# A change to a kernel

A Trainium2 kernel in raw Bass. Each change is traced through the code before it is run; then its result is given, and at the end why.

## The inputs

From the reference program:

~~~python
D_MODEL = 1024
BATCH = 1
SEQ = 256
DEPTH = 1
N_MIXERS = 2
EPS = 1e-6
ATT_Q_HEADS = 16
ATT_KV_HEADS = 4
ATT_GROUP = ATT_Q_HEADS // ATT_KV_HEADS
ATT_HEAD_DIM = 64
WINDOW = 128
ATT_BLOCK = 128
REL_BUCKETS = 32
REL_MAX_DIST = 128
RET_HEADS = 4
RET_QK_DIM = D_MODEL // RET_HEADS
RET_V_DIM = 2 * RET_QK_DIM
RET_CHUNK = 128
ROPE_BASE = 10000.0
FFN_HIDDEN = -(-8 * D_MODEL // (3 * 256)) * 256
DEPTH_2 = 2
GRID_W = 64
CTX_LEN = 256
LN_EPS = 1e-5
HEAD_DIM = 64
N_HEADS_A = D_MODEL // (2 * HEAD_DIM)
V_DIM = 2 * HEAD_DIM
QK_W = N_HEADS_A * 2 * HEAD_DIM
V_W = N_HEADS_A * V_DIM
ATTN_OUT = V_W
ATTN_SCALE = HEAD_DIM ** -0.5
Q_BLOCK = 128
ROPE_AXIS_PAIRS = HEAD_DIM // 4
CHUNK = 128
SGU_GROUPS = 4
SGU_W = D_MODEL // 2
SGU_GC = SGU_W // SGU_GROUPS
AB_IN = 2 * QK_W + V_W + 2 * SGU_W
AB_OUT = ATTN_OUT + SGU_W
AB_SPLITS = [QK_W, 2 * QK_W, 2 * QK_W + V_W, 2 * QK_W + V_W + SGU_W]
POOL_WINDOWS = (2, 4, 8, 16)
N_POOL_GROUPS = len(POOL_WINDOWS)
P_HEADS = 8
def setup_inputs(seed=0):
    out = dict(first_inputs(seed))
    for name, value in second_inputs(seed + 1).items():
        if name != "x":
            out[name + "_2"] = value
    return out
def setup_inputs(seed=0):
    import zlib
    import numpy as np
    out = dict(_drawn_inputs(seed))
    spreads = {}
    factors = {'att_sink': 64.0,
     'mix_norm_pre': 3.535,
     'mix_norm_post': 2.702,
     'ffn_norm_post': 3.246,
     'ada_b_2': 2.995,
     'diff_lam_2': 5.476,
     'diff_norm_g_2': 23.652,
     'sgu_ln_g_2': 22.225,
     'sgu_ln_b_2': 45.488,
     'sgu_b_2': 7.431,
     'pool_scale_2': 4.878}
    for name, (base, spread) in spreads.items():
        noise = np.random.default_rng([zlib.crc32(name.encode()), seed]).standard_normal(out[name].shape)
        drawn = base * np.exp(spread * noise) if base else spread * noise
        out[name] = __import__('jax').numpy.asarray(drawn.astype(out[name].dtype))
    for name, factor in factors.items():
        out[name] = (out[name] * factor).astype(out[name].dtype)
    return out
~~~

## The kernel

This version passes the check below. Parts that the changes do not touch are left out, as marked.

~~~python
from contextlib import ExitStack
import numpy as np
import concourse.bass as bass
from concourse import mybir
F32 = mybir.dt.float32
F32R = mybir.dt.float32r
U32 = mybir.dt.uint32
I32 = mybir.dt.int32
ALU = mybir.AluOpType
ACT = mybir.ActivationFunctionType
X = mybir.AxisListType.X
D = 1024
EPS = 1e-6
LN_EPS = 1e-5
ALPHA = 4.0 ** 0.25
HID = 2816
# ... lines 17 to 24 stand in the diff
    def __init__(self, e):
        self.e, self.seen = e, {}
    def wait_ge(self, sem, value):
        if self.seen.get(id(sem), 0) < value:
            self.e.wait_ge(sem, value)
            self.seen[id(sem)] = value
def vada(m):
    return m + 1 + min(max(m - 23, 0), 8)
def quarters(n):
    return 8 if IN <= n < AO and 4 <= WIN_ORDER[n - IN] < 12 else 4
def make_plan():
    plan = []
    P = lambda *t: plan.append(t)
# ... lines 38 to 41 left out
    def ada(*ms):
        for m in ms:
            P("lda", m)
            P("ada", m)
# ... lines 46 to 61 left out
    def row(w, h, b):
        if h == 0:
            P("rowv", w)
        else:
            P("rowp", w, h - 1, b)
            P("rowa", w, h - 1, b)
# ... lines 68 to 108 left out
    for n in range(22):
# ... lines 110 to 121 left out
        if 0 <= n - 2 < 16:
            P("an", n - 2)
        if n in adas:
            ada(adas[n])
# ... lines 126 to 133 left out
        elif n == 18:
            P("mod", 2, 0)
            P("gc")
        if n < 16:
            P("as", n)
        if n >= 19:
# ... lines 140 to 149 stand in the diff
    split(FI + 1)
    at = {2 * k: 24 + k for k in range(8)} | {18: 32, 20: 33}
    for i in range(22):
        n = FI + i
        P("ldw", n + 2)
        if i < 3:
            row(1, i, 3)
        if i in at:
            ada(at[i])
        if i == 16:
            mod(3, 3)
            mod(4, 3)
        gemm(n, bank(low))
# ... lines 163 to 182 stand in the diff
    for c in range(8):
        xt(2, c, 4 + c % 4)
    split(IN + 1)
    def products():
        group, rope, pend = 0, 0, None
        for i in range(16):
            n, tile = IN + i, WIN_ORDER[i]
            for q in range(quarters(n)):
# ... lines 191 to 195 left out
                if q == 3:
                    P("evac", n, b, rope)
# ... lines 198 to 211 left out
    def step(b):
        while due:
            mod(due.pop(), b)
        m = next(steps, None)
        if m is not None:
            ada(m)
            if m in mods:
                due.append(mods[m])
    def turn_head(h, b):
        P("xp", 4, h, b)
        P("xt", 4, h, b)
        P("xl", 4, h)
# ... lines 224 to 236 left out
    for k in range(20):
        if k < 8:
            xt(3, k, k % 4)
        if k == 8:
            P("lam")
            P("gn8")
# ... lines 243 to 294 stand in the diff
        pass
    for _ in part(5):
        pass
# ... lines 298 to 300 left out
    def route(ly, t, h):
# ... lines 302 to 304 left out
        for piece in range(1, 6):
            P("rt", ly, t, h, piece)
            if piece == 5:
                ready.add((ly, t, h))
# ... lines 309 to 482 left out
class Places:
    def __init__(self, plan):
        self.at, count = {}, {}
        self.bank, self.ev, self.rs, self.rn = {}, {}, {}, {}
# ... lines 487 to 491 left out
        for kind, *a in plan:
# ... lines 493 to 498 left out
            if kind == "evac":
                n = a[0]
                if not (FI <= n < FO and (n - FI) % 2):
                    ev += 1
                self.ev[n] = ev
                if n >= IN and WIN_ORDER[n - IN] < 8:
# ... lines 505 to 509 left out
            if kind in ("xt", "gate"):
                uses += 1
                self.use[name] = uses
                if kind == "xt":
                    halves[a[1] % 2] += 1
                    self.turned_by[name] = halves[a[1] % 2]
# ... lines 516 to 522 stand in the diff
                rn += 1
                self.rn[name] = rn
            if kind in ("tt", "btp"):
# ... lines 526 to 554 left out
def build(nc, I, out):
    ctx = ExitStack()
    with ctx:
        BASE = 16512
        plan = make_plan()
        nth = Places(plan)
        where = tenants(plan)
        def at(name, kb, shape, dt=F32):
# ... lines 563 to 572 left out
        XS = at("XS", 0, [128, 2, D])
        H = at("H", 8, [128, 2, D])
        R = [at(f"R{i}", 16 + 4 * i, [128, D]) for i in range(6)]
# ... lines 576 to 578 left out
        ACC = at("ACC", 44, [128, 2048])
        junk = at("junk", 60, [128, 1024])[:, :]
# ... lines 581 to 593 left out
        ACX = at("ACX", 190, [128, 2048])
# ... lines 595 to 618 left out
        ones, one8 = sb("ones", [128, 128]), sb("one8", [128, 8])
# ... lines 620 to 622 left out
        MC = [sb(f"MC{i}", [128, 48]) for i in range(3)]
        MX = sb("MX", [128, 16])
        G1c, G2c, G2c2 = sb("G1c", [128, 16]), sb("G2c", [128, 8]), sb("G2c2", [128, 16])
        GN, tiny = sb("GN", [128, 1]), sb("tiny", [128, 1])
        SZ = sb("SZ", [128, 16])
        bs, mv = sb("bs", [128, 2, 2, 6]), sb("mv", [128, 2, 2])
        st = sb("st", [128, 64])
# ... lines 630 to 637 left out
        lam = st[:, 16:17]
        PS = ctx.enter_context(nc.psum_tensor("PS", [128, 8, 512], F32))
# ... lines 640 to 655 left out
        def yb(t):
            return PS[:, 4 + 2 * t:6 + 2 * t, :].rearrange("p a b -> p (a b)")
# ... lines 658 to 665 left out
        units = [(s2, i, t) for s2 in range(2) for i in range(4) for t in range(2)]
        order = [(t, hd) for hd in range(8) for t in range(2)]
        d_cp, d_x, d_sm, d_sm2, d_tab, d_sk, d_td, d_be = (sem("d_" + n) for n in (
            "cp", "x", "sm", "sm2", "tab", "sk", "td", "be"))
        d_ctx, d_lam, d_gn, d_r5, d_r1, d_k, d_out = (sem("d_" + n) for n in (
            "ctx", "lam", "gn", "r5", "r1", "k", "out"))
        d_slot = [sem(f"d_slot{k}") for k in range(len(WS))]
        d_gath = {k: sem(f"d_gath{k}") for k in RING}
        g_init, g_an, g_gn8 = (sem("g_" + n) for n in ("init", "an", "gn8"))
        (p_small, p_mod, p_xt, p_bias, p_part, p_y, p_as, p_at, p_ao, p_row, p_rope, p_ds, p_dt, p_do, p_gate, p_tt,
         p_pq, p_rt, p_dg, p_pi, p_band, p_grp, p_po) = (sem("p_" + n) for n in (
             "small", "mod", "xt", "bias", "part", "y", "as", "at", "ao", "row", "rope", "ds", "dt", "do", "gate",
             "tt", "pq", "rt", "dg", "pi", "band", "grp", "po"))
        p_x = sem("p_x")
        (a_cs, a_sq, a_rt, a_nm, a_hi, a_xtm, a_xth, a_ev, a_ff, a_as, a_at, a_ao, a_rv, a_row, a_lam, a_gsq, a_ds,
         a_dt, a_ob, a_tt, a_pq, a_ex, a_ge, a_cg, a_dg, a_pi, a_band, a_grp) = (sem("a_" + n) for n in (
# ... lines 682 to 692 stand in the diff
            k, n, _ = where[name]
            return WS[k], d_gath[k] if name[0] == "ga" else d_slot[k], 16 * (n + 1)
        def vacated(name):
# ... lines 696 to 717 left out
        XTS = [(H, XH, XL, G1c, MC[0]), (H, XH, XL, G2c, MC[0][:, 24:32]), (XS, XH, XL, G1c, MC[1]),
# ... lines 719 to 745 left out
        def _(e):
            w = Once(e)
            for kind, *a in plan:
# ... lines 749 to 756 left out
                elif kind in ("ldw", "lda", "ldq", "ldp"):
# ... lines 758 to 764 left out
                    elif kind == "lda":
                        m = a[0]
                        src = I["ada_w"][0] if m < 24 else I["ada_w_2"][m // 24 - 1]
# ... lines 768 to 827 left out
        def _(e):
            w = Once(e)
            for kind, *a in plan:
# ... lines 831 to 858 left out
                elif kind == "gn8":
                    w.wait_ge(v_gn, 1)
                    w.wait_ge(g_init, 4)
                    e.tensor_scalar(gn8[:, :], zero8[:, :], GN[:, 0:1], None, ALU.add).then_inc(g_gn8, 1)
# ... lines 863 to 873 left out
                        d_gath[k], 16)
        @block.scalar
        def _(e):
# ... lines 877 to 910 stand in the diff
                    z = slice(1024 * i, 1024 * i + 1024)
                    w.wait_ge(arrived, count)
                    if n >= 2:
                        w.wait_ge(p_part, n - 1)
                    act(WH[n % 2][:, z], d[:, z], ACT.Copy).then_inc(a_hi, 1)
                elif kind == "xt":
                    i, c, b = a
                    src, dh, dl, scale, bias = XTS[i]
                    u = nth.use["xt", i, c] - 1
                    z = XT[:, u % 3, :]
                    if c % 2:
                        w.wait_ge(p_xt, nth("xp", i, c))
                        if i == 4:
                            w.wait_ge(g_gn8, 1)
                        else:
                            w.wait_ge(v_g, 1 if i == 0 else 2) if i < 2 else w.wait_ge(v_s12, i - 1)
# ... lines 927 to 933 left out
                    if i == 3:
                        w.wait_ge(v_add, 4)
                    act(dh[:, c, :], z, ACT.Copy).then_inc(a_xth, 1)
                elif kind == "evac":
                    n = a[0]
                    b = a[1] if len(a) > 1 else nth.bank[n]
                    if n < IN:
                        w.wait_ge(p_part, n + 1)
                    elif quarters(n) == 8:
                        w.wait_ge(p_x, nth.dual[n])
                    else:
                        w.wait_ge(p_part, n + 1)
                    if n < WO and QKV_ORDER[n] < 4:
                        for m in range(2):
                            o = QT[:, 2 * QKV_ORDER[n] + m, :].rearrange("p (t n) -> p t n", t=2)[:, :, ::-1]
                            q = act(o, PS[:, b, m * 256:(m + 1) * 256].rearrange("p (t n) -> p t n", t=2), ACT.Copy,
                                    scale=0.125)
# ... lines 951 to 985 left out
                elif kind == "evc":
                    n, b = a
                    tile = WIN_ORDER[n - IN]
                    w.wait_ge(p_part, n + 1)
                    if tile < 8:
                        h = 2 * (tile - 4)
                        act(K2[:, h:h + 2, 0:256], two(b), ACT.Copy).then_inc(a_ev, 1)
                    else:
                        z = slice((tile - 8) * 256, (tile - 7) * 256)
                        act(V2[:, 0:2, z], two(b), ACT.Copy).then_inc(a_ev, 1)
# ... lines 996 to 1003 left out
                elif kind == "at":
# ... lines 1005 to 1008 left out
                    act(PTb[n % 2][:, :, :], PS[:, 2, :].rearrange("p (j k) -> p j k", j=4), ACT.Copy).then_inc(
                        a_at, 1)
                elif kind == "ao":
                    n = a[0]
                    s2, i, t = units[n]
                    w.wait_ge(p_ao, n + 1)
                    act(chunk(AOH, 4 * s2 + i, t), PS[:, 3, 0:128][:, ::-1], ACT.Copy).then_inc(a_ao, 1)
                elif kind == "rowv":
                    r = a[0]
                    col, dst, via, plus = ROWS[r]
                    if r < 2:
                        w.wait_ge(v_gc, 2)
# ... lines 1021 to 1027 stand in the diff
                        w.wait_ge(v_x, nth("x", 1))
                    elif r == 9:
                        w.wait_ge(v_x, nth("x", 5))
                    elif r:
                        w.wait_ge(p_row, 2 * r)
                    act(heads(via), col.unsqueeze(2).to_broadcast([128, 8, 128]), ACT.Identity,
                        bias=ones[:, 0:1] if plus else 0.0).then_inc(a_rv, 1)
                elif kind == "rowa":
                    r, q, b = a
                    w.wait_ge(p_row, 2 * r + q + 1)
                    if r == 1:
                        w.wait_ge(a_row, 2)
                    elif r == 2:
                        w.wait_ge(v_add, 2)
# ... lines 1042 to 1045 left out
                    elif r == 9:
                        w.wait_ge(v_rn, nth.rn["brn", 1])
                    act(ROWS[r][1][:, q * 512:(q + 1) * 512], PS[:, b, :], ACT.Copy).then_inc(a_row, 1)
                elif kind == "lam":
                    w.wait_ge(v_lam, 1)
                    act(st[:, 18:20], st[:, 18:20], ACT.Exp).then_inc(a_lam, 1)
                elif kind == "gn" and a[0] == 1:
                    w.wait_ge(v_gm, 1)
                    w.wait_ge(v_rope, 8)
                    for t in range(2):
                        if t:
                            w.wait_ge(a_gsq, 1)
                        act(RO[0][:, :], gv[:, t, :], ACT.Square, bias=st[:, 8 + t:9 + t],
                            accum_out=st[:, 10 + t:11 + t]).then_inc(a_gsq, 1)
                    sqrt_of(st[:, 10:12], nth.rs["gn", 1])
                elif kind == "gate":
                    g = a[0]
# ... lines 1063 to 1069 stand in the diff
                    if n < 3:
                        for s, k in y_free:
                            w.wait_ge(s, k)
# ... lines 1073 to 1097 stand in the diff
                    t = a[-1]
                    sqrt_of(mv[:, t, 1:2], nth.rs[(kind, *a)])
                elif kind in ("tt", "bte"):
                    ly, t = a if kind == "tt" else (None, a[0])
                    scale, bias = (G2c2[:, 0:8], G2c2[:, 8:16]) if kind == "tt" else (G1c, MC[2])
                    for half in range(2) if kind == "tt" else (a[1],):
# ... lines 1104 to 1106 left out
                        if kind == "tt":
                            w.wait_ge(v_sc, ly + 1)
                            if ly == 0:
                                w.wait_ge(p_part, 65)
# ... lines 1111 to 1119 left out
                elif kind == "pqe":
# ... lines 1121 to 1123 left out
                    act(PQ[:, 4 * s4 + i, lo:hi], PS[:, b, lo:hi], ACT.Copy).then_inc(a_pq, 1)
                elif kind == "rt" and a[3] == 3:
# ... lines 1126 to 1128 left out
                    act(g, g, ACT.Exp, accum_out=mg[:, 0:1]).then_inc(a_ex, 1)
                elif kind == "tail":
# ... lines 1131 to 1136 left out
                    act(CG[:, j:j + 1], CF[:, j:j + 1], ACT.Copy, scale=GT[t][:, j:j + 1]).then_inc(a_cg, 1)
# ... lines 1138 to 1155 left out
        def _(e):
            w = Once(e)
            own = Count()
            def rstd(z, n, eps, place):
                e.tensor_scalar(z, z, 1.0 / n, eps, ALU.mult, ALU.add).then_inc(v_ms, 1)
                w.wait_ge(a_rt, place)
                e.reciprocal(z, z).then_inc(v_rs, 1)
                w.wait_ge(v_rs, place)
            def res_norm(name, t, y, row):
                n = nth.rn[name]
                e.tensor_tensor(H[:, t, :], y, row[:, :], ALU.mult).then_inc(v_rb, 1)
                w.wait_ge(v_rb, n)
                if name == ("rn", 0, t):
                    w.wait_ge(p_xt, nth("xp", 2, 7))
                e.scalar_tensor_tensor(out=XS[:, t, :], in0=XS[:, t, :], scalar=ALPHA, in1=H[:, t, :],
                                       op0=ALU.mult, op1=ALU.add).then_inc(v_own, 1)
                w.wait_ge(v_own, own.up())
                e.bn_stats(bs[:, t, 0, :], XS[:, t, 0:512])
                e.bn_stats(bs[:, t, 1, :], XS[:, t, 512:1024]).then_inc(v_own, 1)
                w.wait_ge(v_own, own.up())
                e.bn_aggr(mv[:, t, :], bs[:, t, :, :]).then_inc(v_own, 1)
                w.wait_ge(v_own, own.up())
                z = mv[:, t, 1:2]
                place = nth.rs[name]
                e.tensor_scalar(z, z, LN_EPS, None, ALU.add).then_inc(v_ms, 1)
                w.wait_ge(a_rt, place)
                e.reciprocal(z, z).then_inc(v_rs, 1)
                w.wait_ge(v_rs, place)
                e.tensor_scalar(XS[:, t, :], XS[:, t, :], mv[:, t, 0:1], z, ALU.subtract, ALU.mult).then_inc(v_rn, 1)
            def affine(dst, src, grow, brow):
                e.tensor_tensor(dst, src, grow[:, :], ALU.mult).then_inc(v_own, 1)
# ... lines 1187 to 1191 left out
            for kind, *a in plan:
# ... lines 1193 to 1200 left out
                elif kind == "bias":
                    w.wait_ge(d_sk, 16)
                    e.tensor_scalar(SK[:, :], SK[:, :], -1.0, None, ALU.mult).then_inc(v_sk, 1)
                    w.wait_ge(p_bias, 1)
# ... lines 1205 to 1235 stand in the diff
                    both = 24 <= m < 32
                    w.wait_ge(arrived, count)
                    w.wait_ge(a_cs, 1)
                    for x in range(2 if both else 1):
                        dst, col = (ACX, 16) if x else (ACC, 0 if m < 24 else 8)
                        sc = CS[:, col + m % 8:col + m % 8 + 1]
                        if m % 8 == 0:
                            if m:
                                w.wait_ge(p_mod, m // 8 + (1 if m > 24 else 0))
                            if m == 24:
                                w.wait_ge(p_part, FI)
                            e.tensor_scalar(dst[:, :], d[:, :], sc, None, ALU.mult).then_inc(v_ada, 1)
                        else:
                            w.wait_ge(v_ada, vada(m - 1) - (1 - x if both else 0))
                            e.scalar_tensor_tensor(out=dst[:, :], in0=d[:, :], scalar=sc, in1=dst[:, :], op0=ALU.mult,
                                                   op1=ALU.add).then_inc(v_ada, 1)
                elif kind == "mod":
# ... lines 1253 to 1259 left out
                    e.tensor_tensor(dst, PS[:, b, 0:16], bias, ALU.add).then_inc(v_mod, 1)
# ... lines 1261 to 1266 left out
                elif kind == "g":
                    if a[0] == 1:
                        w.wait_ge(v_mod, 1)
                        e.scalar_tensor_tensor(out=G1c[:, 0:8], in0=MC[0][:, 8:16], scalar=1.0, in1=C1[:, c_mp:c_mp + 8],
                                               op0=ALU.add, op1=ALU.mult).then_inc(v_g, 1)
                    else:
                        w.wait_ge(v_mod, 3)
                        e.scalar_tensor_tensor(out=G2c[:, :], in0=MC[0][:, 32:40], scalar=1.0, in1=C1[:, c_fp:c_fp + 8],
                                               op0=ALU.add, op1=ALU.mult).then_inc(v_g, 1)
# ... lines 1276 to 1279 left out
                elif kind == "xt":
                    i, c, b = a
                    src, dh, dl, scale, bias = XTS[i]
# ... lines 1283 to 1299 left out
                elif kind == "evac":
                    n = a[0]
                    if FI <= n < FO and (n - FI) % 2:
# ... lines 1303 to 1307 left out
                        e.tensor_tensor(z[:, :], z[:, :], PS[:, b, :], ALU.mult).then_inc(v_ff, 1)
                        h = GH[:, 2 * g:2 * g + 2, :].rearrange("p a b -> p (a b)")
                        w.wait_ge(a_ff, g + 1)
                        e.tensor_tensor(GL[:, 2 * g:2 * g + 2, :].rearrange("p a b -> p (a b)"), z[:, :], h.bitcast(F32),
                                        ALU.subtract).then_inc(v_ffl, 1)
# ... lines 1313 to 1331 left out
                elif kind == "an":
# ... lines 1333 to 1335 left out
                    e.tensor_tensor(z[:, 8:10], z[:, 4:6], z[:, 6:8], ALU.add).then_inc(v_own, 1)
                    w.wait_ge(v_own, own.up())
                    e.reciprocal(z[:, 10:12], z[:, 8:10]).then_inc(v_an, 1)
                elif kind == "aol":
                    n = a[0]
                    s2, i, t = units[n]
                    w.wait_ge(a_ao, n + 1)
                    e.tensor_tensor(chunk(AOL, 4 * s2 + i, t), PS[:, 3, 0:128][:, ::-1],
                                    chunk(AOH, 4 * s2 + i, t).bitcast(F32), ALU.subtract).then_inc(v_ao, 1)
                elif kind == "gc":
                    w.wait_ge(v_mod, 2)
# ... lines 1347 to 1362 stand in the diff
                    e.tensor_tensor(lp[:, 64:128], lamb[:, 128:192], lamb[:, 192:256], ALU.mult).then_inc(v_own, 1)
                    w.wait_ge(v_own, own.up())
                    e.tensor_reduce(st[:, 18:20], lp.rearrange("p (a b) -> p a b", a=2), X, ALU.add).then_inc(v_lam, 1)
                    w.wait_ge(a_lam, 1)
                    e.tensor_tensor(lam, st[:, 19:20], st[:, 18:19], ALU.subtract).then_inc(v_own, 1)
                    w.wait_ge(v_own, own.up())
                    e.tensor_scalar(lam, lam, -0.2, None, ALU.add).then_inc(v_lam, 1)
                    w.wait_ge(v_small, 2)
                    e.tensor_scalar(GN[:, :], C2[:, c_dn:c_dn + 1], 0.8, None, ALU.mult).then_inc(v_gn, 1)
                elif kind == "rope2":
# ... lines 1373 to 1378 left out
                    e.tensor_tensor(dst, two(4), sinT.unsqueeze(1).to_broadcast([128, 2, 256]),
                                    ALU.mult).then_inc(v_rp, 1)
                    w.wait_ge(v_rp, i + 1)
                    e.tensor_tensor(dst, dst, x, ALU.add).then_inc(v_rope, 1)
                elif kind == "gn":
# ... lines 1384 to 1390 left out
                    elif i == 1:
                        m, q = st[:, 8:10], st[:, 10:12]
                        e.tensor_scalar(m, m, -1.0 / 512, None, ALU.mult).then_inc(v_gm, 1)
                        w.wait_ge(a_gsq, 2)
                        rstd(q, 512, LN_EPS, nth.rs["gn", 1])
                    else:
                        t = i - 2
                        x = gv[:, t, :]
                        e.tensor_scalar(x, x, st[:, 8 + t:9 + t], st[:, 10 + t:11 + t], ALU.add, ALU.mult).then_inc(v_own, 1)
# ... lines 1400 to 1403 left out
                        e.tensor_tensor(x, x, lnr[:, 512:1024], ALU.add).then_inc(v_gvn, 1)
                elif kind == "gate":
                    g = a[0]
                    u = nth.use["gate", g] - 1
# ... lines 1408 to 1410 left out
                    for t in range(2):
                        q = e.tensor_tensor(x[:, t * 128:(t + 1) * 128], PS[:, b, t * 128:(t + 1) * 128], bsr[:, g, :],
                                            ALU.add)
                    q.then_inc(v_gb, 1)
                    w.wait_ge(v_gb, g + 1)
# ... lines 1416 to 1422 stand in the diff
                    if n >= 3:
                        w.wait_ge(p_dt, n - 2)
                    e.tensor_reduce(z[:, 0:2], PS[:, 0:2, :], X, ALU.max, negate=True).then_inc(v_own, 1)
                    w.wait_ge(v_own, own.up())
                    e.tensor_scalar(z[:, 0:2], z[:, 0:2], 0.125, None, ALU.mult).then_inc(v_dm, 1)
                elif kind == "dn":
                    n = a[0]
                    z = st[:, 24 + 8 * (n % 3):32 + 8 * (n % 3)]
                    E0, E1 = Eb[2 * (n % 3)][:, :], Eb[2 * (n % 3) + 1][:, :]
                    w.wait_ge(a_ds, 2 * n + 2)
                    e.reciprocal(SZ[:, n:n + 1], z[:, 2:3])
                    e.reciprocal(z[:, 5:6], z[:, 3:4]).then_inc(v_own, 1)
                    w.wait_ge(v_own, own.up())
                    w.wait_ge(v_lam, 2)
                    e.scalar_tensor_tensor(out=z[:, 6:7], in0=z[:, 5:6], scalar=z[:, 2:3], in1=lam, op0=ALU.mult,
                                           op1=ALU.mult).then_inc(v_own, 1)
                    w.wait_ge(v_own, own.up())
                    e.scalar_tensor_tensor(out=E0, in0=E1, scalar=z[:, 6:7], in1=E0, op0=ALU.mult,
                                           op1=ALU.add).then_inc(v_dn, 1)
                elif kind == "hs":
# ... lines 1443 to 1445 left out
                    w.wait_ge(v_dn, 4 * p + 4)
# ... lines 1447 to 1449 left out
                    e.tensor_scalar(z, z, 1.0 / 128, LN_EPS, ALU.mult, ALU.add).then_inc(v_ms, 1)
                elif kind == "hs2":
                    p = a[0]
                    z, sz = st[:, 48 + 4 * (p % 2):52 + 4 * (p % 2)], SZ[:, 4 * p:4 * p + 4]
                    place = nth.rs["hs", p]
                    w.wait_ge(a_rt, place)
                    e.reciprocal(z, z).then_inc(v_rs, 1)
                    w.wait_ge(v_rs, place)
# ... lines 1458 to 1509 left out
                elif kind in ("tt", "bte"):
                    t = a[1] if kind == "tt" else a[0]
                    for half in range(2) if kind == "tt" else (a[1],):
                        if not nth.on_dve(kind, t, half):
                            continue
                        if kind == "tt":
                            w.wait_ge(p_tt, nth.tt_p["tt", *a, half])
                            scale, bias = G2c2[:, 0:8], G2c2[:, 8:16]
# ... lines 1518 to 1522 left out
                        else:
                            w.wait_ge(p_tt, nth.tt_p["btp", t, half])
                            scale, bias = G1c, MC[2]
# ... lines 1526 to 1557 left out
                elif kind == "rt":
                    ly, t, h, piece = a
                    place = nth("rt", ly, t, h, max(piece, 1))
# ... lines 1561 to 1642 left out
        def _(e):
            w = Once(e)
            free = {b: [] for b in range(8)}
# ... lines 1646 to 1679 left out
            def out_part(n, i, r, nk, x, q):
# ... lines 1681 to 1693 left out
                if 2 * i + 2 == nk and q == 1:
                    p.then_inc(p_y, 1)
# ... lines 1696 to 1698 left out
            def xin(i, t):
# ... lines 1700 to 1702 left out
                w.wait_ge(a_xth, nth.use["gate", i - 8])
                w.wait_ge(v_xtl, nth.use["gate", i - 8])
                return chunk(GSH, i - 8, t), chunk(GSL, i - 8, t)
            for kind, *a in plan:
# ... lines 1707 to 1717 left out
                elif kind == "bias":
# ... lines 1719 to 1721 left out
                    free[3] = [(v_bias, 1)]
                elif kind == "modp":
                    s, b = a
                    src = ACX if s == 4 else ACC
# ... lines 1726 to 1728 left out
                    for j in range(16):
                        p = e.matmul(PS[:, b, j:j + 1], src[:, j * 128:(j + 1) * 128], ones[:, 0:1],
                                     start=True, stop=True)
                    p.then_inc(p_mod, 1)
                    free[b] = [(v_mod, s + 1)]
                elif kind == "xp":
# ... lines 1735 to 1742 stand in the diff
                        w.wait_ge(d_ctx, 16)
                    else:
                        w.wait_ge(v_hs, c // 2 + 1)
                    take(b)
                    for t in range(2):
                        x = OB[c // 2 % 2][:, 2 * (c % 2) + t, :] if i == 4 else src[:, t, c * 128:(c + 1) * 128]
                        p = e.transpose(PS[:, b, t * 128:(t + 1) * 128], x, ident)
                    p.then_inc(p_xt, 1)
                    free[b] = [(a_xtm if c % 2 else v_xtm, nth.turned_by["xt", i, c])]
                elif kind == "gq":
# ... lines 1753 to 1759 left out
                    elif n < FI:
                        c = 4 * (n - WO) + 4
                        w.wait_ge(a_ao, c)
                        w.wait_ge(v_ao, c)
                        p = out_part(n, n - WO, n - WO, 8, both(AOH, AOL), q)
                    elif n < FO:
# ... lines 1766 to 1769 left out
                        half = (n - FI) % 2
                        free[b] = [(v_ff, (n - FI) // 2 + 1)] if half else [(a_ev, nth.ev[n])]
                    elif n < IN:
                        w.wait_ge(a_ff, 11)
                        w.wait_ge(v_ffl, 11)
                        p = out_part(n, n - FO, n - FO, 22, both(GH, GL), q)
                    elif n < AO:
# ... lines 1777 to 1782 left out
                            p.then_inc(p_x, 1)
                        free[b] = [(a_ev, nth.evc[n] if q > 3 else nth.ev[n])]
                    else:
# ... lines 1786 to 1794 stand in the diff
                    w.wait_ge(a_ev, nth.ev[5 if s2 else 2])
                    for j in range(2):
                        hp = slice(64 * j, 64 * j + 64)
# ... lines 1798 to 1801 left out
                    free[0], free[1] = [(v_as, 2 * n + 1)], [(v_as, 2 * n + 2)]
# ... lines 1803 to 2067 left out
~~~

## The check

Each version is built for the chip and then run in the instruction-level simulator with its race detector on. The run must end, and the outputs must be finite and agree with the reference within bounds. A version can fail by a data race, a semaphore race, a deadlock, NaN or inf, wrong values, a read of memory that it has not written, or a refusal by the build. The simulator fills memory that was never written with NaN and refuses most reads of bytes that still belong to an earlier tile. The race detector takes semaphore waits and drains, with what follows from them, as order. Queue order serves between TensorE's matmuls and transposes, except in the row-tile case below; on another engine it does not order a compute instruction's write after an earlier compute instruction's read, whatever the distance. It also counts as data races, when nothing orders them, two engines on one PSUM bank and 32-partition quadrant, reads included; two matmuls from different row tiles of one tiling mode into one bank and quadrant; and two Pool instructions in which different Q7 cores both read or both write the same 16 partitions, the cores being counted from each operand's start partition. A wait on an engine's compute instruction covers its earlier compute instructions. Most reads of SBUF or PSUM bytes last written under another tensor's name are refused, padding included.

## Change 1, to the kernel above

~~~diff
--- before.py
+++ after.py
@@ -17,8 +17,8 @@
 NEG = -1e30
 QKV, WO, FI, FO, IN, AO, END = 0, 6, 10, 32, 43, 59, 65
 QKV_ORDER = [0, 1, 4, 5, 2, 3]
-WIN_ORDER = [0, 4, 8, 1, 5, 9, 14, 2, 6, 10, 15, 3, 7, 11, 12, 13]
-AO_ORDER = [0, 1, 4, 5, 2, 3]
+WIN_ORDER = [0, 4, 8, 1, 5, 9, 2, 6, 10, 3, 7, 11, 14, 15, 12, 13]
+AO_ORDER = [0, 1, 2, 4, 5, 3]
 MOD_SLICE = [0, 1, 2, 3, 3, 4, 5, 6, 7, 8]
 RING = list(range(2, 11)) + [13, 14, 15]
 class Once:
@@ -140,10 +140,9 @@
             row(0, n - 19, 1)
     P("ldw", FI + 1)
     gemm(WO + 3)
-    P("rms", 1)
-    P("addn", 0)
-    P("rms", 2)
-    P("normed", 1)
+    P("post", 0, 0)
+    P("post", 0, 1)
+    P("pre")
     P("g", 2)
     for c in range(8):
         xt(1, c, bank(low))
@@ -163,20 +162,18 @@
         P("evac", n)
         split(n + 2)
     P("s12")
-    at = {0: 34, 1: 35, 2: 36, 3: 37, 4: 38, 5: 39, 8: 40, 9: 41}
+    at = {0: [34], 1: [35], 2: [36], 3: [37], 4: [38], 5: [39], 8: [40, 41], 9: [42]}
     for i in range(11):
         n = FO + i
         P("ldw", n + 2)
-        if i in at:
-            ada(at[i])
+        ada(*at.get(i, []))
         if i == 7:
             mod(5, 3)
         gemm(n)
         if i < 10:
             split(n + 2)
-    ada(42)
-    P("rms", 3)
-    P("addn", 1)
+    P("post", 1, 0)
+    P("post", 1, 1)
     P("ring3")
     P("ldctx")
     P("ldlam")
@@ -243,52 +240,61 @@
         if k % 5 == 4:
             step(5)
         next(g)
-    norms = {9: 0, 10: 1, 11: 2, 12: 3}
-    gates = {(13, 0): 0, (13, 4): 1, (14, 2): 2, (14, 4): 3}
-    for n in range(16):
-        for k in range(6):
-            if k == 0 and n:
-                P("dt", n - 1)
-                if n >= 4 and n % 4 == 1:
+    norms = {(14, 2): 0, (15, 0): 1, (15, 4): 2, (16, 0): 3}
+    gates = {(16, 3): 0, (16, 4): 1, (17, 1): 2, (17, 3): 3}
+    units = range(16)
+    for n in range(18):
+        for k in range(5):
+            if k == 0 and n - 2 in units:
+                P("do", n - 2)
+            elif k == 1:
+                if n in units:
+                    P("ds", n)
+                if n - 2 in units:
+                    P("dc", n - 2)
+            elif k == 2:
+                if n - 1 in units:
+                    P("dt", n - 1)
+                if n in units:
+                    P("dm", n)
+                if n > 4 and n % 4 == 1:
+                    P("hs", n // 4 - 1)
+            elif k == 3:
+                if n - 1 in units:
+                    P("da", n - 1)
+                if n in units:
+                    P("de", n)
+                if n > 4 and n % 4 == 1:
+                    P("hq", n // 4 - 1)
+                if n > 5 and n % 4 in (2, 3):
+                    turn_head(2 * ((n - 6) // 4) + n % 4 - 2, 4 if n < 14 else 3)
+            else:
+                if n in units:
+                    P("dn", n)
+                if n > 4 and n % 4 == 1:
                     P("hs2", n // 4 - 1)
-            elif k == 1:
-                P("ds", n)
-            elif k == 3 and n:
-                P("do", n - 1)
-                if n % 4 == 0:
-                    P("hs", n // 4 - 1)
-            elif k == 4:
-                P("dn", n)
-            elif k == 5:
-                if n >= 4 and n % 4 in (1, 2):
-                    turn_head(2 * (n // 4 - 1) + n % 4 - 1, 4 if n < 13 else 3)
-                if n in norms:
-                    P("gn", norms[n])
-            if k == 2 or k == 5 and n % 2:
-                step(5 if n < 13 else 2)
-            if n in (6, 7, 8) and k == 2:
+            if k == 4 or k == 0 and n % 2:
+                step(5 if n < 15 else 2)
+            if n in (6, 7, 8) and k == 4:
                 row(2, n - 6, 5)
+            if (n, k) in norms:
+                P("gn", norms[n, k])
             if (n, k) in gates:
-                P("gate", gates[n, k], 2)
-            if k < 5 or n >= 4:
-                next(g)
-    P("dt", 15)
+                P("gate", gates[n, k], k % 2)
+            if (n, k) == (17, 0):
+                P("rowv", 3)
+            if n == 17 and k in (2, 4):
+                row(3, k // 2, k // 2 - 1)
+            next(g)
+    turn_head(6, 2)
     next(g)
-    step(0)
-    P("do", 15)
-    P("hs", 3)
-    next(g)
-    P("rowv", 3)
-    row(3, 1, 0)
-    next(g)
-    row(3, 2, 1)
-    P("hs2", 3)
+    turn_head(7, 3)
     P("rowv", 4)
     next(g)
-    turn_head(6, 2)
     row(4, 1, 0)
-    turn_head(7, 3)
+    next(g)
     row(4, 2, 1)
+    next(g)
     P("fold", 0)
     P("sc", 0)
     for _ in g:
@@ -516,7 +522,7 @@
             if kind in ("xl", "gate"):
                 lows += 1
                 assert self.use[("xt", *a) if kind == "xl" else name] == lows
-            if kind in ("rms", "hs", "rn", "brn", "frn") or name == ("gn", 1):
+            if kind in ("rms", "pre", "post", "hs", "rn", "brn", "frn") or name == ("gn", 1):
                 rs += 1
                 self.rs[name] = rs
             if kind in ("rn", "brn", "frn"):
@@ -682,11 +688,11 @@
              "cs", "sq", "rt", "nm", "hi", "xtm", "xth", "ev", "ff", "as", "at", "ao", "rv", "row", "lam", "gsq",
              "ds", "dt", "ob", "tt", "pq", "ex", "ge", "cg", "dg", "pi", "band", "grp"))
         (v_own, v_small, v_ms, v_rs, v_nm, v_ada, v_mod, v_lo, v_g, v_xtm, v_xtl, v_sk, v_bias, v_as, v_am, v_ad, v_an,
-         v_ao, v_gc, v_nb, v_add, v_ff, v_ffl, v_s12, v_rp, v_rope, v_lam, v_gn, v_gm, v_gvn, v_gb, v_gx, v_dm, v_dn,
+         v_ao, v_gc, v_nb, v_adh, v_add, v_ff, v_ffl, v_s12, v_rp, v_rope, v_lam, v_gn, v_gm, v_gvn, v_gb, v_gx, v_dm, v_dn,
          v_hs, v_fold, v_sc, v_rb, v_rn, v_tt, v_r7, v_sub, v_ei, v_gt, v_h, v_x, v_cols, v_dot) = (
              sem("v_" + n) for n in (
                  "own", "small", "ms", "rs", "nm", "ada", "mod", "lo", "g", "xtm", "xtl", "sk", "bias", "as", "am",
-                 "ad", "an", "ao", "gc", "nb", "add", "ff", "ffl", "s12", "rp", "rope", "lam", "gn", "gm", "gvn",
+                 "ad", "an", "ao", "gc", "nb", "adh", "add", "ff", "ffl", "s12", "rp", "rope", "lam", "gn", "gm", "gvn",
                  "gb", "gx", "dm", "dn", "hs", "fold", "sc", "rb", "rn", "tt", "r7", "sub", "ei", "gt", "h",
                  "x", "cols", "dot"))
         def slot(*name):
@@ -877,34 +883,56 @@
             w = Once(e)
             def act(o, i, f, **kw):
                 return e.activation(o, i, f, **kw)
-            def sqrt_of(z, n):
+            def sqrt_of(z, n, scale=1.0):
                 w.wait_ge(v_ms, n)
-                act(z, z, ACT.Sqrt).then_inc(a_rt, 1)
+                act(z, z, ACT.Sqrt, scale=scale).then_inc(a_rt, 1)
             for kind, *a in plan:
                 if kind == "init":
                     w.wait_ge(v_small, 1)
                     act(CS[:, :], C1[:, 0:24], ACT.Silu).then_inc(a_cs, 1)
                 elif kind == "rms":
-                    r = a[0]
                     w.wait_ge(g_init, 2)
                     act(tiny[:, :], ones[:, 0:1], ACT.Sqrt)
-                    if r == 0:
-                        w.wait_ge(d_x, 16)
-                    elif r == 2:
-                        w.wait_ge(v_add, 2)
+                    w.wait_ge(d_x, 16)
+                    act(junk, XS[:, 0, :], ACT.Square, accum_out=st[:, 0:1]).then_inc(a_sq, 1)
+                    sqrt_of(st[:, 0:2], nth.rs["rms", 0])
+                elif kind == "normed":
+                    w.wait_ge(v_rs, nth.rs["rms", 0])
+                    act(H[:, 0, :], XS[:, 0, :], ACT.Copy, scale=st[:, 0:1]).then_inc(a_nm, 1)
+                elif kind == "post":
+                    r, t = a
+                    o, done = 56 + 4 * r + 2 * t, 1 + 7 * r + 2 * t
+                    if t == 0:
+                        act(tiny[:, :], ones[:, 0:1], ACT.Sqrt)
+                        w.wait_ge(p_y, r + 1)
                     else:
-                        w.wait_ge(p_y, r // 2 + 1)
+                        w.wait_ge(p_part, IN if r else FI)
                     if r:
-                        w.wait_ge(a_sq, r)
-                    if r == 3:
                         w.wait_ge(p_row, 4)
-                    act(junk, XS[:, 0, :] if r % 2 == 0 else yb(0), ACT.Square,
-                        accum_out=st[:, 2 * r:2 * r + 1]).then_inc(a_sq, 1)
-                    sqrt_of(st[:, 2 * r:2 * r + 2], nth.rs["rms", r])
-                elif kind == "normed":
-                    i = a[0]
-                    w.wait_ge(v_rs, nth.rs["rms", 2 * i])
-                    act(H[:, 0, :], XS[:, 0, :], ACT.Copy, scale=st[:, 4 * i:4 * i + 1]).then_inc(a_nm, 1)
+                    for i in range(2):
+                        w.wait_ge(a_sq, done + i)
+                        if i:
+                            w.wait_ge(v_nb, 4 * r + 2 * t + 1)
+                        act(junk[:, 512 * i:512 * i + 512], PS[:, 4 + 2 * t + i, :], ACT.Square,
+                            accum_out=st[:, o + i:o + i + 1]).then_inc(a_sq, 1)
+                    sqrt_of(st[:, o:o + 1], nth.rs["post", r, t], 1.0 / D)
+                elif kind == "pre":
+                    w.wait_ge(v_add, 1)
+                    w.wait_ge(a_sq, 5)
+                    act(junk, XS[:, 0, :], ACT.Square, accum_out=st[:, 2:3]).then_inc(a_sq, 1)
+                    for i in range(2):
+                        if i:
+                            w.wait_ge(v_add, 2)
+                        else:
+                            w.wait_ge(v_adh, 2)
+                        w.wait_ge(a_sq, 6 + i)
+                        act(junk[:, 512 * i:512 * i + 512], XS[:, 1, 512 * i:512 * i + 512], ACT.Square,
+                            accum_out=st[:, 3 + i:4 + i]).then_inc(a_sq, 1)
+                    sqrt_of(st[:, 2:4], nth.rs["pre",], 1.0 / D)
+                    w.wait_ge(v_rs, nth.rs["pre",])
+                    for i in range(2):
+                        z = slice(512 * i, 512 * i + 512)
+                        act(H[:, 0, z], XS[:, 0, z], ACT.Copy, scale=st[:, 2:3]).then_inc(a_nm, 1)
                 elif kind == "split":
                     n, i = a
                     d, arrived, count = slot("ldw", n)
@@ -1021,7 +1049,7 @@
                     else:
                         w.wait_ge(v_mod, 7 if r < 6 else 10)
                     if r == 1:
-                        w.wait_ge(a_sq, 3)
+                        w.wait_ge(a_sq, 8)
                     elif r == 2:
                         w.wait_ge(v_lam, 1)
                     elif r == 5:
@@ -1063,7 +1091,7 @@
                     w.wait_ge(v_gx, g + 1)
                     w.wait_ge(p_part, IN + 14)
                     act(GSH[:, g, :], XT[:, (nth.use["gate", g] - 1) % 3, :], ACT.Copy).then_inc(a_xth, 1)
-                elif kind == "ds":
+                elif kind == "de":
                     n = a[0]
                     z = st[:, 24 + 8 * (n % 3):32 + 8 * (n % 3)]
                     w.wait_ge(v_dm, n + 1)
@@ -1073,25 +1101,25 @@
                     for m in range(2):
                         act(Eb[2 * (n % 3) + m][:, :], PS[:, m, :], ACT.Exp, bias=z[:, m:m + 1],
                             scale=0.125, accum_out=z[:, 2 + m:3 + m]).then_inc(a_ds, 1)
-                elif kind == "dt":
+                elif kind == "da":
                     n = a[0]
                     w.wait_ge(p_dt, n + 1)
                     if n >= 2:
                         w.wait_ge(p_do, n - 1)
                     act(aTb[n % 2][:, :], PS[:, 2, :], ACT.Copy).then_inc(a_dt, 1)
-                elif kind == "do":
+                elif kind == "dc":
                     n = a[0]
                     w.wait_ge(p_do, n + 1)
                     if n >= 8:
                         w.wait_ge(p_xt, nth("xp", 4, 2 * (n // 4) - 3))
                     else:
-                        w.wait_ge(a_sq, 4)
+                        w.wait_ge(a_sq, 12)
                     act(OB[n // 4 % 2][:, n % 4, :], PS[:, 3, 0:128], ACT.Copy)
                     if n:
                         w.wait_ge(a_ob, n)
                     o = 48 + n % 8
                     act(DOT[:, :], PS[:, 3, 0:128], ACT.Square, accum_out=st[:, o:o + 1]).then_inc(a_ob, 1)
-                elif kind == "hs":
+                elif kind == "hq":
                     o = 48 + 4 * (a[0] % 2)
                     sqrt_of(st[:, o:o + 4], nth.rs["hs", a[0]])
                 elif kind in ("rn", "brn", "frn"):
@@ -1205,31 +1233,59 @@
                     w.wait_ge(d_tab, 32)
                     e.tensor_tensor(tabs[:, :], PS[0:16, 3, :], tabk[0:16, 512:1024], ALU.add).then_inc(v_bias, 1)
                 elif kind == "rms":
-                    r = a[0]
-                    src = XS[:, 1, :] if r % 2 == 0 else yb(1)
-                    if r == 0:
-                        w.wait_ge(d_x, 16)
-                    elif r == 2:
-                        w.wait_ge(v_add, 2)
-                    else:
-                        w.wait_ge(p_part, FI if r == 1 else IN)
-                    e.bn_stats(bs[:, 1, 0, :], src[:, 0:512])
-                    e.bn_stats(bs[:, 1, 1, :], src[:, 512:1024]).then_inc(v_own, 1)
+                    w.wait_ge(d_x, 16)
+                    e.bn_stats(bs[:, 1, 0, :], XS[:, 1, 0:512])
+                    e.bn_stats(bs[:, 1, 1, :], XS[:, 1, 512:1024]).then_inc(v_own, 1)
                     w.wait_ge(v_own, own.up())
                     e.bn_aggr(mv[:, 1, :], bs[:, 1, :, :]).then_inc(v_own, 1)
                     w.wait_ge(v_own, own.up())
-                    z = st[:, 2 * r + 1:2 * r + 2]
+                    z = st[:, 1:2]
                     e.scalar_tensor_tensor(out=z, in0=mv[:, 1, 0:1], scalar=mv[:, 1, 0:1], in1=mv[:, 1, 1:2],
                                            op0=ALU.mult, op1=ALU.add).then_inc(v_own, 1)
                     w.wait_ge(v_own, own.up())
                     e.tensor_scalar(z, z, float(D), None, ALU.mult).then_inc(v_own, 1)
                     w.wait_ge(v_own, own.up())
-                    w.wait_ge(a_sq, r + 1)
-                    rstd(st[:, 2 * r:2 * r + 2], D, EPS, nth.rs["rms", r])
+                    w.wait_ge(a_sq, 1)
+                    rstd(st[:, 0:2], D, EPS, nth.rs["rms", 0])
                 elif kind == "normed":
-                    i = a[0]
-                    w.wait_ge(v_rs, nth.rs["rms", 2 * i])
-                    e.tensor_scalar(H[:, 1, :], XS[:, 1, :], st[:, 4 * i + 1:4 * i + 2], None, ALU.mult).then_inc(v_nm, 1)
+                    w.wait_ge(v_rs, nth.rs["rms", 0])
+                    e.tensor_scalar(H[:, 1, :], XS[:, 1, :], st[:, 1:2], None, ALU.mult).then_inc(v_nm, 1)
+                elif kind == "post":
+                    r, t = a
+                    o, done, place = 56 + 4 * r + 2 * t, 1 + 7 * r + 2 * t, nth.rs["post", r, t]
+                    z = st[:, o:o + 1]
+                    if t == 0:
+                        w.wait_ge(p_y, r + 1)
+                    else:
+                        w.wait_ge(p_part, IN if r else FI)
+                    w.wait_ge(a_row, 2 + 2 * r)
+                    w.wait_ge(p_xt, nth("xp", r, 7))
+                    for i in (1, 0):
+                        c = slice(512 * i, 512 * i + 512)
+                        if i == 0:
+                            w.wait_ge(a_sq, done + 1)
+                        e.tensor_tensor(H[:, t, c], PS[:, 4 + 2 * t + i, :], R[r][:, c], ALU.mult).then_inc(v_nb, 1)
+                    w.wait_ge(a_sq, done + 2)
+                    e.tensor_scalar(z, z, st[:, o + 1:o + 2], D * EPS, ALU.add, ALU.add).then_inc(v_ms, 1)
+                    w.wait_ge(a_rt, place)
+                    e.reciprocal(z, z).then_inc(v_rs, 1)
+                    w.wait_ge(v_rs, place)
+                    w.wait_ge(v_nb, 4 * r + 2 * t + 2)
+                    for i in range(2):
+                        c = slice(512 * i, 512 * i + 512)
+                        e.scalar_tensor_tensor(out=XS[:, t, c], in0=H[:, t, c], scalar=z, in1=XS[:, t, c], op0=ALU.mult,
+                                               op1=ALU.add).then_inc(v_add if i else v_adh, 1)
+                elif kind == "pre":
+                    place = nth.rs["pre",]
+                    w.wait_ge(a_sq, 8)
+                    e.tensor_scalar(st[:, 3:4], st[:, 3:4], st[:, 4:5], D * EPS, ALU.add, ALU.add)
+                    e.tensor_scalar(st[:, 2:3], st[:, 2:3], D * EPS, None, ALU.add).then_inc(v_ms, 1)
+                    w.wait_ge(a_rt, place)
+                    e.reciprocal(st[:, 2:4], st[:, 2:4]).then_inc(v_rs, 1)
+                    w.wait_ge(v_rs, place)
+                    for i in range(2):
+                        c = slice(512 * i, 512 * i + 512)
+                        e.tensor_scalar(H[:, 1, c], XS[:, 1, c], st[:, 3:4], None, ALU.mult).then_inc(v_nm, 1)
                 elif kind == "ada":
                     m = a[0]
                     d, arrived, count = slot("lda", m)
@@ -1347,16 +1403,6 @@
                     e.tensor_tensor(MC[0][:, 16:24], MC[0][:, 16:24], C1[:, 88:96], ALU.mult).then_inc(v_gc, 1)
                     w.wait_ge(v_mod, 3)
                     e.tensor_tensor(MC[0][:, 40:48], MC[0][:, 40:48], C1[:, 96:104], ALU.mult).then_inc(v_gc, 1)
-                elif kind == "addn":
-                    r = a[0]
-                    so = 2 + 4 * r
-                    w.wait_ge(a_row, 2 + 2 * r)
-                    w.wait_ge(p_xt, nth("xp", r, 7))
-                    for t in range(2):
-                        e.scalar_tensor_tensor(out=H[:, t, :], in0=yb(t), scalar=st[:, so + t:so + t + 1],
-                                               in1=R[r][:, :], op0=ALU.mult, op1=ALU.mult).then_inc(v_nb, 1)
-                        w.wait_ge(v_nb, 2 * r + t + 1)
-                        e.tensor_tensor(XS[:, t, :], XS[:, t, :], H[:, t, :], ALU.add).then_inc(v_add, 1)
                 elif kind == "lam":
                     w.wait_ge(d_lam, 16)
                     e.tensor_tensor(lp[:, 0:64], lamb[:, 0:64], lamb[:, 64:128], ALU.mult)
@@ -1416,7 +1462,7 @@
                     w.wait_ge(a_ev, nth.ev_u[g // 2])
                     e.tensor_tensor(x, x, uT[:, g, :], ALU.mult).then_inc(v_gx, 1)
                     low(GSL[:, g, :], x, GSH[:, g, :], u)
-                elif kind == "ds":
+                elif kind == "dm":
                     n = a[0]
                     z = st[:, 24 + 8 * (n % 3):32 + 8 * (n % 3)]
                     w.wait_ge(p_ds, n + 1)
@@ -1735,8 +1781,11 @@
                     i, c, b = a
                     src = XTS[i][0]
                     if i < 2:
-                        w.wait_ge(a_nm, i + 1)
-                        w.wait_ge(v_nm, i + 1)
+                        n = i and (3 if c > 3 else 2)
+                        w.wait_ge(a_nm, n or 1)
+                        w.wait_ge(v_nm, n or 1)
+                    elif i == 2 and c < 4:
+                        w.wait_ge(v_adh, 4)
                     elif i == 2:
                         w.wait_ge(v_add, 4)
                     elif i == 3:
@@ -1786,9 +1835,9 @@
                         p = out_part(n, n - AO, AO_ORDER[n - AO], 12, xin, q)
                     if q == quarters(n) - 1:
                         p.then_inc(p_part, 1)
-                elif kind == "addn":
-                    for t in range(2):
-                        free[4 + 2 * t] = free[5 + 2 * t] = [(v_nb, 2 * a[0] + t + 1)]
+                elif kind == "post":
+                    r, t = a
+                    free[4 + 2 * t], free[5 + 2 * t] = [(v_nb, 4 * r + 2 * t + 2)], [(a_sq, 3 + 7 * r + 2 * t)]
                 elif kind == "as":
                     n = a[0]
                     s2, i, t = units[n]
~~~

### Trace

1. The diff in order.
- WIN_ORDER and AO_ORDER are permuted.
- `rms 1/addn 0/rms 2/normed 1` become `post 0 0`, `post 0 1`, `pre`; `rms 3/addn 1` become `post 1 t`.
- `ada(41)` moves to i=8 and `ada(42)` moves inside the FO loop.
- The attention loop becomes 18 steps of 5, with gates, norms, rows and head turns moved.
- `rs` counting takes `pre` and `post`; semaphore v_adh is new.
- ACT: new `post`/`pre` (banks 4-7, junk, st columns 2-4 and 56-63, H, a_sq, a_nm); `ds/dt/do/hs` renamed `de/da/dc/hq`; constants a_sq 8 and 12.
- DVE: `post`/`pre` (v_nb, v_adh, v_add, v_nm, H, XS); `ds` becomes `dm`.
- PE: `xp` waits for i<2 and i==2; bank release under `post`.

2. The a_sq count. `rms` gives 1. post(0,0) has done=1 and ends at 3; post(0,1) has done=3 and ends at 5. `pre` waits 5, makes 6, then waits 6 and 7 and ends at 8. post(1,0) has done=1+7=8 and ends at 10; post(1,1) ends at 12. Row 1 waits 8 and `dc` waits 12, so both constants match. Each junk write comes after a wait on the previous a_sq, and r=1 also keeps `p_row, 4`.

3. Do ACT and DVE meet in one PSUM bank? For (0,0), ACT squares bank 4 while DVE multiplies bank 5 (i=1 first). ACT takes bank 5 after `v_nb >= 1`, and DVE takes bank 4 after `a_sq >= done + 1` = 2. For (1,1) the values are v_nb 7 and a_sq 11, banks 6 and 7. v_nb runs 1..8, matching 4r+2t+1. The Trainium skill's PSUM page makes two engines on one bank and quadrant an error, reads included; here they alternate. PE may still be writing banks 6,7 while t=0 is read, but those are other banks, and t=1 waits p_part FI or IN.

4. PE's release: `free[4+2t]` is v_nb 4r+2t+2, DVE's read of the even bank, which itself followed ACT's. `free[5+2t]` is a_sq 3+7r+2t = done+2, ACT's read of the odd bank, which followed DVE's. At r=1, t=1 these are v_nb 8 and a_sq 12. Both are last readers.

5. The arithmetic and st. z = s0 + s1 + D*EPS, then Sqrt with scale 1/D, then reciprocal: the rstd of mean + EPS. Multiplying H = y*R by z equals the old (y*z)*R. st has 64 columns; o reaches 62, o+1 = 63. `hs` uses 48..55 and `dm` up to 47. Both accum columns are written by ACT before DVE's wait on done+2. In `pre`, columns 3 and 4 are row 1's halves and column 2 is row 0; Sqrt reads 2:4 after v_ms on the second tensor_scalar, which covers the first. DVE waits v_rs before reading column 3, and ACT does before column 2.

6. H and XS reuse. DVE waits `p_xt` of xp(r,7) before writing H. The STT waits v_nb 4r+2t+2 and v_rs before reading H and z. `pre` has ACT overwrite H[:,0]: its v_rs wait covers DVE's earlier reads. DVE overwrites H[:,1] after reading it in post(0,1); queue order alone would not serve, but its a_rt wait follows ACT's `v_add, 2` wait. XS row 1 is squared by halves after v_adh 2 and v_add 2; row 0 after v_add 1.

7. Partial transposes. For i=1, c<=3 waits a_nm and v_nm 2, c>3 waits 3; `normed` gave 1 and `pre` gives 2 and 3, lower half first. Four chunks of 128 are 512 columns. For i=2, c<4 waits v_adh 4: the last first-half write, with t=0 entirely earlier on DVE. The rest waits v_add 4. Half boundaries agree.

8. Do ACT and DVE block each other? DVE post(0,0) needs a_rt, which ACT gives after v_ms; ACT's post(0,1) needs v_nb 3, which DVE gives after finishing (0,0). Each `rs` event has one v_ms, one a_rt and one v_rs. hs at n=5,9,13,17 has k=2,3,4 for its three parts; gn 1 at (15,0) does not fall between.

9. The attention pipeline. n=0: ds, dm, de, dn. n=1: ds(1), dt(0), da(0). n=2: do(0) at k=0, dc(0) at k=1. Middle, n=10: do(8), dc(8) waits xp(4,1), issued at n=7. de(10) overwrites Eb slot 1 of unit 7; dm(10) waited p_dt 8, so dt(7) is done. da(9) waits p_do 8, freeing aTb[1]. Last: ds(15) at n=15, dt(15) at 16, do(15) and dc(15) at 17, then hs(3). hs(0) at n=5 comes after dc(3) at k=1. Nothing on PE waits for a later PE item here.

10. Do products outrun their inputs? Assuming one yield per quarter, the 16 IN tiles take 4*8+8*8=96; the first loop takes 20, and step (n,k) takes 20+5n+k. Tiles 3 and 7 end by 75 and ds(12) is at 81. Tiles 14,15 end at 87, (13,2); gn 0 is at (14,2). Tiles 12,13 end at 95, (15,0); gates start at (16,3). AO order 0,1,2,4,5,3: heads 4,5 are needed at 104, (16,4), and turned at n=14,15; gates 0,1 at 108, (17,3), and made in step 16; gates 2,3 at 112, after the loop; heads 6,7 at 116, after both turn_head calls. Explicit calls total 114, under 116, so no StopIteration.

11. Banks at the end. Bank 3 alternates do and turned heads at n=14,15; in plan order each evacuator precedes the next user. AO starts at (15,1), when steps and turns have left banks 4,5. Gates use 1,0,1,1, after the last ds; row 3 uses 0 and 1 around gate 3. rowv 3 at (17,0) comes after 30 step calls; formerly it came after 29, so v_mod 7 is planned. ROWS' buffers, the vacated lists and y_free are left out.

12. The ada items: 40 still follows `mod(5)` at i=7, so its p_mod 6 wait is met by an earlier item. One extra semaphore is small against the 256 on the core, of which some are reserved.

13. Weighing: no printed line yields a fault. The riskiest new access is the shared reading of banks 4-7 by ACT and DVE, closed by `w.wait_ge(v_nb, 4 * r + 2 * t + 1)` and `w.wait_ge(a_sq, done + 1)`. The remaining doubt is row 3's earlier place against hidden buffers. The forecast is a pass.

Verdict before the run: it passes the check (chance of passing: 77 in 100).

### Result

The version deadlocked.

~~~text
DeadlockException: Deadlock detected!
simulate(): machine quiescent with 42 timeline(s) still parked — deadlock:
  core 0 I-15004: parked on SemWait { wait: SyncWait { sync_type: semaphore, id: 203, ant_name: Some("v_ada"), wait_mode: sem_ge_imm, wait_value: Some(56), wait_reg: None }, receive_overhead_ns: 29 }
  core 0 I-3255: parked on SemWait { wait: SyncWait { sync_type: semaphore, id: 231, ant_name: Some("v_dm"), wait_mode: sem_ge_imm, wait_value: Some(1), wait_reg: None }, receive_overhead_ns: 4 }
  core 0 I-386: parked on SemWait { wait: SyncWait { sync_type: semaphore, id: 205, ant_name: Some("v_lo"), wait_mode: sem_ge_imm, wait_value: Some(98), wait_reg: None }, receive_overhead_ns: 0 }
  core 0 I-606: parked on SemWait { wait: SyncWait { sync_type: semaphore, id: 241, ant_name: Some("v_ei"), wait_mode: sem_ge_imm, wait_value: Some(1), wait_reg: None }, receive_overhead_ns: 8 }
[cut]
~~~

## Trying a fix

The visible lines park four timelines out of 42, and the rest is cut. `v_dm` 1 is the scalar engine's wait in `de` 0. `v_ada` 56 is `vada(47)`, likely the tensor engine's `modp` 6. In the new loop the first test is `k == 0 and n - 2 in units`. At n = 0 and n = 1 it is false for k = 0, so control falls through to the bare `else` and plans `dn`. At (0, 0) the vector engine reaches `dn` 0, which waits for `a_ds` 2. Only `de` 0 gives that, and it waits for `dm` 0, planned behind at (0, 2). `ada` 47 is behind as well. `v_lo` 98 and `v_ei` 1 are likely followers. The repair must keep `dn` to k = 4, once per unit. Guarding the `else` cures both surplus items at their one source.

~~~diff
--- before.py
+++ after.py
@@ -269,5 +269,5 @@
                 if n > 5 and n % 4 in (2, 3):
                     turn_head(2 * ((n - 6) // 4) + n % 4 - 2, 4 if n < 14 else 3)
-            else:
+            elif k == 4:
                 if n in units:
                     P("dn", n)
~~~

With the guard, units 0 and 1 run `ds`, `dm`, `de`, `dn` in that order, and `v_dn` rises once per unit, so sixteen times as its waits count. No other step changes, because from n = 2 to n = 17 the k = 0 test holds. The run has not yet reached the reordered windows, the late norms and gates, or row 3 in the last steps. Waits on left-out lines there may hide a second fault, which keeps the chance moderate. Chance of passing: 71 in 100.

The patched version passed the check.

The pass confirms that the stray `dn` items caused the deadlock, and that no second fault lay behind it for this check; the patched version was not run on a chip. The patch cures the fault at its source, adds no wait and gives up no part of the change. That `v_lo` and `v_ei` merely followed, and that `v_ada` was the wait in `modp` 6, rested partly on left-out lines; the pass fits these readings without testing them alone.

## Why change 1 failed

The rule that decides the case: an engine whose queue is strict FIFO, as the Trainium skill's PSUM page says of VectorE, cannot reach a producer planned behind a consumer that waits for it, even through another engine. The order follows from the plan's code. Before the change `P("dn", n)` stood under its own `elif k == 4:`, so a k that matched no branch planned nothing. A chip would hang on the same cycle (not run).

The trace in hindsight. Step 9 went wrong: "n=0: ds, dm, de, dn." The run by hand took k=0 as empty when `do` has no unit, where the printed chain plans a `dn`. The same step's n=1 line lacks a dn(1) before ds(1).

Step 1 listed the attention loop as rewritten but did not note that the explicit test for k=4 was gone.

Step 8 asked whether the two engines block each other but examined only post, a_rt, hs and gn 1, not dn against dm. Step 13's "no printed line yields a fault" is therefore false. The counts of products in step 10 are untouched, since the stray branch adds no `next(g)`, and the patched version keeps them.

To carry over. When a schedule loop is rewritten as an if/elif chain whose last branch is a bare `else`, evaluate every (n, k) of the first and last trips, including those where a compound first condition fails, and check that each consumer comes after its producer on an in-order engine.
